# A change to a kernel

A Trainium2 kernel in raw Bass. Each change is traced through the code before it is run; then its result is given, and at the end why.

## The inputs

From the reference program:

~~~python
D_MODEL = 1024
BATCH = 1
SEQ = 512
DEPTH = 1
DEC_BATCH = 8
DEC_SEQ = 4
PAST_LEN = 2048
PAGE_SIZE = 128
DN_HEADS = 8
DN_HEAD_DIM = 128
DN_WIDTH = DN_HEADS * DN_HEAD_DIM
CONV_W = 4
DN_CONV_CH = 3 * DN_WIDTH
DN_CHUNK = 64
NSA_HEADS = 16
NSA_KV_HEADS = 2
NSA_GROUP = NSA_HEADS // NSA_KV_HEADS
NSA_HEAD_DIM = 64
NSA_WIDTH = NSA_HEADS * NSA_HEAD_DIM
NSA_KV_WIDTH = NSA_KV_HEADS * NSA_HEAD_DIM
CMP_BLOCK = 32
CMP_STRIDE = 16
CMP_RATIO = CMP_BLOCK // CMP_STRIDE
SLC_BLOCK = 64
N_SELECT = 16
WINDOW = 512
Q_BLOCK = 64
N_EXPERTS = 64
TOP_K = 6
N_GROUPS = 8
TOPK_GROUPS = 4
D_EXPERT = 256
D_SHARED = 256
ROUTED_SCALE = 2.5
MOE_BLOCK = 128
D_IN_PROJ = 4 * DN_WIDTH + 2 * DN_HEADS + NSA_WIDTH + 6 * NSA_KV_WIDTH + 3 * NSA_HEADS + 2 * D_MODEL
DEEPNORM_ALPHA = (2.0 * DEPTH) ** 0.25
DEEPNORM_BETA = (8.0 * DEPTH) ** -0.25
LN_EPS = 1e-5
RMS_EPS = 1e-6
NEG = -1e30
FORCE_BONUS = 1e6
F32 = jnp.float32
kernel_name = 'hybrid_gdn_nsa_moe_deepnorm_step'
~~~

The reference program's inputs, by name, type and shape:

~~~text
x_prompt: float32 [1, 512, 1024]
x_sample: float32 [8, 4, 1024]
cache_cmp_kv: float32 [1, 160, 128, 2, 2, 64]
cache_slc_kv: float32 [1, 160, 128, 2, 2, 64]
cache_win_kv: float32 [1, 8, 512, 2, 2, 64]
state_delta_S: float32 [1, 8, 8, 128, 128]
state_delta_conv: float32 [1, 8, 3, 3072]
page_table: int32 [8, 16]
w_in: float32 [1, 1024, 8000]
dn_conv_w: float32 [1, 4, 3072]
dn_A_log: float32 [1, 8]
dn_dt_bias: float32 [1, 8]
dn_norm_w: float32 [1, 128]
nsa_cmp_w1: float32 [1, 2, 2048, 64]
nsa_cmp_pos: float32 [1, 2, 32, 64]
nsa_cmp_w2: float32 [1, 2, 64, 64]
w_out: float32 [1, 1024, 1024]
ln1_g: float32 [1, 1024]
ln1_b: float32 [1, 1024]
w_router: float32 [1, 1024, 64]
b_router: float32 [1, 64]
w_exp_gate: float32 [1, 64, 1024, 256]
w_exp_up: float32 [1, 64, 1024, 256]
w_exp_down: float32 [1, 64, 256, 1024]
w_sh_gate: float32 [1, 1024, 256]
w_sh_up: float32 [1, 1024, 256]
w_sh_down: float32 [1, 256, 1024]
ln2_g: float32 [1, 1024]
ln2_b: float32 [1, 1024]
~~~

## The kernel

This version passes the check below. Parts that the changes do not touch are left out, as marked.

~~~python
from contextlib import ExitStack
import numpy as np
import concourse.bass as bass
from concourse import mybir
D = 1024
NP_TOK = 512
NB, NT = 8, 4
NS_TOK = NB * NT
NTOK = NP_TOK + NS_TOK
PAST, PAGE, NPOOL = 2048, 128, 160
NPG = PAST // PAGE
H, DH = 8, 128
CH = 3 * H * DH
QH, KVH, G, HD = 16, 2, 8, 64
WIN = 512
NE, DE = 64, 256
ALPHA = 2.0 ** 0.25
NEG = -1e30
P = 128
KD = D // P
NTILE = 5
# ... lines 22 to 27 left out
NCMP_P = 31
NCMP_S = 127
NBLK = 33
TOP_K = 6
ROUTED_SCALE = 2.5
ARENA = 38720
FIXED = 3
WIDE = [0, 1, 2] + [7 + 5 * n for n in range(11)]
FAR = 8192
RING = 6
GRING = 20
# ... lines 39 to 124 left out
def build(nc, io):
# ... lines 126 to 128 left out
    AX = mybir.AxisListType
    ctx = ExitStack()
    with ctx:
        def sb(name, shape, dt=fp32):
            return ctx.enter_context(nc.sbuf_tensor(name, shape, dt))
        def sem(name):
            taken.append(nc.alloc_semaphore(name=f"{name}_{stage[0]}"))
            return taken[-1]
# ... lines 137 to 154 left out
        hT = sb("hT", [P, KD, NTOK])
        kvt = sb("kvt", [P, NTILE, KVW])
        ident = sb("ident", [P, P])
# ... lines 158 to 166 left out
        arena = sb("arena", [P, ARENA])
        psum = ctx.enter_context(nc.psum_tensor("bank", [P, 8 * 512], fp32))
        banks = [psum[:, i * 512:(i + 1) * 512] for i in range(8)]
# ... lines 170 to 182 left out
        b.at = ARENA - RING * D
        wh = [b(KD, P) for _ in range(RING)]
        b.at = 0
# ... lines 186 to 196 left out
        rn = b(2, NTOK)
        gb = b(2, NTILE, P)
        kbT = b(NTOK)
        eg = b(NTOK)
        qgT = b(NTOK)
# ... lines 202 to 218 left out
        oT = b(NTOK)
        sgz = b(2, NTOK)
        cg = b(3, 27)
        assert b.at <= ARENA - RING * D, b.at
        q = Carve()
        qA = q(QH, NP_TOK)
        mgB = q(8, NTOK)
# ... lines 226 to 232 left out
        low = q.at
        q.at = low
# ... lines 235 to 244 left out
        assert q.at <= ARENA - RING * D
# ... lines 246 to 249 left out
        assert q.at <= tail
        q.at = tail
# ... lines 252 to 256 left out
        assert q.at <= ARENA, q.at
        q.at = low
# ... lines 259 to 269 left out
        at = q.at
        PTp.append(q(2, 5 * 512))
        assert q.at <= few, (q.at, few)
        q.at = at
        cmp_bias = q(4, QH, NCMP_P)
        sc_c = q(2, QH, 32)
        assert q.at <= at + 5 * 1024
        bf16 = mybir.dt.bfloat16
        flat = [v.rearrange("p k n -> p (k n)") for v in (xT, qA)]
        q.at = low
# ... lines 280 to 285 left out
        assert q.at <= few, (q.at, few)
        q.at = few
# ... lines 288 to 294 left out
        assert q.at <= tail, (q.at, tail)
        q.at = tail
# ... lines 297 to 299 left out
        assert q.at <= ARENA, q.at
        pages_at = lambda v: v.rearrange("p (g c) -> p g c", c=512)
        early = arena[:, 8192 + 8 * NTOK + NTILE * QH * 3:][:, 0:4 * 512]
# ... lines 303 to 311 left out
        spare.at = 0
        spare_flat = kvt.rearrange("p t c -> p (t c)")
        def sp_(*shape):
            n = width(shape)
            ap = spare_flat[:, spare.at:spare.at + n]
            spare.at += n
            assert spare.at <= 4 * KVW, spare.at
# ... lines 319 to 357 left out
        d.at = KD * NTOK
        x1 = d(NTILE, D)
        lnw = d(4, D)
# ... lines 361 to 363 left out
        slots, slots_half, room, far = lists[:, 0:P], lists[:, P:2 * P], lists[:, 2 * P:2 * P + NE], lists[:, 2 * P + NE:]
        bnst = d(2, 6)
        lnst = d(4)
        keep_d = d.at
        wout = [v[:, 0:KD // 2 * D].rearrange("p (k n) -> p k n", n=D) for v in flat]
        wr = d(KD, NE)
        brow = d(NE)
        tokens = d(NTILE, 3)
        before8 = d(G, G)
        routing = d(2 * NE + 2)
        rt = [d(NTILE, NE) for _ in range(6)]
# ... lines 375 to 380 stand in the diff
        shd = d(2, D)
        shs = [d(DE) for _ in range(3)]
        loads_end = d.at
        d.at = keep_d + 4000
        d.at = loads_end - 2048 - 3 * DE - 4096
# ... lines 386 to 390 left out
        key = d(NE)
        perm = d(NE)
        ranks = d(2)
# ... lines 394 to 415 stand in the diff
        y_rows = nc.dram_tensor("y_rows", (NTOK * TOP_K, D), fp32).ap()
        tk = {n: sb(n, [P, NTILE, H]) for n in ("beta", "gg", "gcum", "bg", "kd", "glast", "hbeta", "tmpa", "tmpb", "tmpc")}
        hb = sb("hb", [P, 2, H])
        page_ids = sb("page_ids", [1, NB * NPG], mybir.dt.int32)
        page_all = sb("page_all", [P, NB * NPG], mybir.dt.int32)
        pair_ids = sb("pair_ids", [P, NGRP], mybir.dt.int32)
# ... lines 422 to 430 left out
        def tok(t):
            return (t * P, P if t < 4 else NS_TOK)
# ... lines 433 to 440 left out
        xt_banked = sem("xt_banked")
# ... lines 442 to 502 left out
        h_ready = sem("h_ready")
# ... lines 504 to 508 left out
        def _(sp):
            for t, (name, dst) in enumerate((("ident", ident[:, :]), ("tri", tri[:, :]), ("tri_s", tri_s[:, :]),
# ... lines 511 to 515 left out
            w = io["w_in"][0].rearrange("(k p) n -> p k n", p=P)
# ... lines 517 to 540 left out
            blocks = [COL_QKV, COL_QKV + D, COL_QKV + 2 * D, COL_Z, COL_MG]
# ... lines 542 to 576 left out
        def _(pe):
            mm, tr = nc.tensor.matmul, nc.tensor.transpose
            pe.wait_ge(consts_in, 16 * 7)
            pe.wait_ge(x_in, 32)
            for t in range(NTILE):
                _, n = tok(t)
                for half in range(2):
# ... lines 584 to 586 left out
                    for k in range(4):
                        last = tr(banks[i % 2][:, k * P:k * P + n], xrow[0:n, t, (4 * half + k) * P:(4 * half + k + 1) * P],
                                  ident[0:n, 0:n])
                    last.then_inc(xt_banked, 1)
            pe.wait_ge(xt_ready, 2 * NTILE)
            pe.wait_ge(wkv_in, 32)
            for t in range(NTILE):
                t0, n = tok(t)
# ... lines 595 to 610 left out
            tr(banks[5][:, 0:96], y[0:96, 0, 0:P], ident[0:96, 0:96]).then_inc(cw_banked, 1)
# ... lines 612 to 637 left out
            def delta(h):
# ... lines 639 to 675 left out
                tr(b6[0:32, P:2 * P], act[:, 2, S0:], ident[:, :]).then_inc(tok_banked, 1)
# ... lines 677 to 692 left out
                tr(b6[0:32, 0:32], U[0:32, 4, 0:32], ident[0:32, 0:32]).then_inc(t_banked, 1)
# ... lines 694 to 761 left out
        def _(sc):
            actv = nc.scalar.activation
            step = Steps(sc, act_step)
            for t in range(NTILE):
                t0, n = tok(t)
                for half in range(2):
                    i = 2 * t + half
                    sc.wait_ge(xt_banked, i + 1)
# ... lines 770 to 825 left out
            def delta(h):
# ... lines 827 to 834 left out
                if h >= 1:
                    sc.wait_ge(h_ready, h)
# ... lines 837 to 1185 left out
        def _(pe):
            mm, tr = nc.tensor.matmul, nc.tensor.transpose
# ... lines 1188 to 1401 left out
            def acc_turned(job):
                pe.wait_ge(od_saved, job + 1)
                bank = turn_bank()
                tr(bank[0:HD, 0:P], acc[:, SAMPLE_JOBS[job][0]], ident[:, :]).then_inc(tr_banked, 1)
            def kept_turned(job):
# ... lines 1407 to 1409 left out
                tr(bank[0:32, 0:P], kept[:, pair % 2, 0:32], ident[:, :]).then_inc(tr_banked, 1)
# ... lines 1411 to 1720 left out
        def _(pool):
# ... lines 1722 to 1727 left out
            for g in range(NGRP):
# ... lines 1729 to 1731 left out
                nc.gpsimd.indirect_dma_start(out=ring[:, g % GRING], out_offset=None, in_=pair_pool,
                                             in_offset=bass.IndirectOffsetOnAxis(ap=pair_ids[:, g:g + 1], axis=0),
                                             bounds_check=NPOOL * 64 - 1, oob_is_err=False).then_inc(page_in[g % GRING], 16)
            slc_pool = io["cache_slc_kv"][0].rearrange("n (j b) s h d -> (n j) (b s h d)", b=2)
            def page_pair(seq, g):
                nc.gpsimd.indirect_dma_start(out=seq_rows[seq][g], out_offset=None, in_=slc_pool,
                                             in_offset=bass.IndirectOffsetOnAxis(ap=pair_ids[:, seq * 8 + g:seq * 8 + g + 1], axis=0),
                                             bounds_check=NPOOL * 64 - 1, oob_is_err=False).then_inc(slc_in[seq], 16)
# ... lines 1740 to 1769 left out
        def _(dve):
# ... lines 1771 to 1826 left out
            wide = lambda v: v.rearrange("p (h o) -> p h o", o=1).to_broadcast([P, QH, NCMP_P])
            def cmp_max(t):
# ... lines 1829 to 1835 left out
                step(V.tensor_tensor(live, live, wide(cst[t % 2]), ALU.subtract), cs_max)
            def cmp_share(t):
                live, c = sc_c[:, t % 2, :, 0:NCMP_P], cst[t % 2]
                dve.wait_ge(cs_exp, t + 1)
                step(V.tensor_reduce(c, live, AX.X, ALU.add))
                step(V.reciprocal(c, c))
                step(V.scalar_tensor_tensor(c, c, cmp_any[:, t:t + 1], g4[:, t, :, 0], ALU.mult, ALU.mult))
                step(V.tensor_tensor(live, live, wide(c), ALU.mult), cs_ready)
# ... lines 1844 to 1892 left out
            def merge(p):
                dve.wait_ge(vals_banked, p + 1)
                step(V.tensor_tensor(mgB[:, p, 0:NP_TOK], banks[6], mgB[:, p, 0:NP_TOK], ALU.mult), acc_used)
                V.tensor_tensor(hT[:, p, 0:NP_TOK], hT[:, p, 0:NP_TOK], mgB[:, p, 0:NP_TOK], ALU.add)
# ... lines 1897 to 1932 left out
            def job_max(job):
# ... lines 1934 to 1952 left out
                V.tensor_reduce(neg_s[:, b:b + 1], low_s[:, b, 0:nc_ + 1], AX.X, ALU.min).then_inc(sd_max, 1)
# ... lines 1954 to 1985 left out
            step(V.tensor_reduce(gate, g3.rearrange("p a (h b) -> p a b h", b=3), AX.X, ALU.add))
# ... lines 1987 to 2002 left out
            step(V.tensor_tensor(hT[:, :, NP_TOK:], hT[:, :, NP_TOK:], mgB[:, :, NP_TOK:], ALU.add), of_ready)
# ... lines 2004 to 2010 left out
        sh_in = sem("sh_in")
        o_banked = sem("o_banked")
        res_ready = sem("res_ready")
# ... lines 2014 to 2020 stand in the diff
        sc_exp = sem("sc_exp")
        lg_saved = sem("lg_saved")
        mask_ready = sem("mask_ready")
# ... lines 2024 to 2030 left out
        first_in = sem("first_in")
# ... lines 2032 to 2041 left out
        def _(sp):
            sp.dma_start(x1[:, 0:4, :], io["x_prompt"][0].rearrange("(t p) d -> p t d", p=P)).then_inc(d_in, 16)
            sp.dma_start(x1[0:NS_TOK, 4, :], io["x_sample"].rearrange("b t d -> (b t) d")).then_inc(d_in, 16)
            for n, name in enumerate(("ln1_g", "ln1_b", "ln2_g", "ln2_b")):
                sp.dma_start(lnw[:, n], io[name].to_broadcast([P, D])).then_inc(d_in, 16)
            sp.dma_start(wr, io["w_router"][0].rearrange("(k p) n -> p k n", p=P)).then_inc(r_in, 16)
            sp.dma_start(brow, io["b_router"].to_broadcast([P, NE])).then_inc(r_in, 16)
            sp.dma_start(before8, io["before8"].rearrange("p (a b) -> p a b", a=G)).then_inc(r_in, 16)
            sp.dma_start(tokens, io["tokens"].rearrange("p (t c) -> p t c", c=3)).then_inc(r_in, 16)
            sp.dma_start(routing, io["routing"]).then_inc(r_in, 16)
            sp.dma_start(lists, io["lists"]).then_inc(r_in, 16)
            sp.dma_start(shgu[:, :, 0:DE], io["w_sh_gate"][0].rearrange("(k p) n -> p k n", p=P)).then_inc(sh_in, 16)
            sp.dma_start(shgu[:, :, DE:], io["w_sh_up"][0].rearrange("(k p) n -> p k n", p=P)).then_inc(sh_in, 16)
# ... lines 2055 to 2071 stand in the diff
            mm, tr = nc.tensor.matmul, nc.tensor.transpose
            for t in range(NTILE):
                t0, n = tok(t)
                if t >= 2:
                    pe.wait_ge(res_ready, 2 * (t - 1))
                for half in range(2):
                    for k in range(KD):
                        last = mm(banks[2 * (t % 2) + half][0:n, :], hT[:, k, t0:t0 + n], wout[k // 4][:, k % 4, half * 512:half * 512 + 512],
                                  start=(k == 0), stop=(k == KD - 1))
                last.then_inc(o_banked, 1)
            for t in range(NTILE):
                t0, n = tok(t)
                pe.wait_ge(x1_ready, t + 1)
                for half in range(2):
# ... lines 2086 to 2088 left out
                    for k in range(4):
                        last = tr(banks[4 + i % 2][:, k * P:k * P + n], x1[0:n, t, (4 * half + k) * P:(4 * half + k + 1) * P], ident[0:n, 0:n])
# ... lines 2091 to 2093 left out
            for t in range(NTILE):
                t0, n = tok(t)
                for k in range(KD):
                    last = mm(banks[6][0:n, t * NE:(t + 1) * NE], xT[:, k, t0:t0 + n], wr[:, k], start=(k == 0), stop=(k == KD - 1))
            last.then_inc(lg_banked, 1)
            pe.wait_ge(sh_in, 48)
            for t in range(NTILE):
                t0, n = tok(t)
                if t >= 1:
                    pe.wait_ge(s_h_ready, t)
                for k in range(KD):
                    last = mm(banks[0][0:n, :], xT[:, k, t0:t0 + n], shgu[:, k], start=(k == 0), stop=(k == KD - 1))
                last.then_inc(s_gu_banked, 1)
                pe.wait_ge(s_h_ready, t + 1)
                for f in range(2):
                    last = tr(banks[1][:, f * P:f * P + n], shs[1][0:n, f * P:f * P + P], ident[0:n, 0:n])
# ... lines 2110 to 2126 left out
            for t in range(NTILE):
                last = tr(banks[4 + t // 4][:, t % 4 * P:t % 4 * P + P], maskg[:, t].rearrange("p a e -> p (a e)"), ident[:, :])
# ... lines 2129 to 2141 left out
                last = mm(banks[7][:, 320:384], ones[:, :], mask[:, u], start=(u == 0), stop=(u == 4))
            last.then_inc(pos_banked, 1)
        @block.scalar
# ... lines 2145 to 2155 stand in the diff
                    i = 2 * t + half
                    sc.wait_ge(x1t_banked, i + 1)
                    actv(xT[:, 4 * half:4 * half + 4, t0:t0 + n], banks[4 + i % 2][:, :].rearrange("p (k n) -> p k n", k=4)[:, :, 0:n],
# ... lines 2159 to 2161 left out
            for t in range(NTILE):
                n = tok(t)[1]
                sc.wait_ge(s_gu_banked, t + 1)
                actv(shs[0][0:n], banks[0][0:n, 0:DE], ACT.Silu).then_inc(s_sg_ready, 1)
# ... lines 2166 to 2172 left out
        def _(dve):
# ... lines 2174 to 2176 left out
            def norm(t, i, gain, done):
                n = tok(t)[1]
                for half in range(2):
                    step(V.bn_stats(bnst[0:n, half], x1[0:n, t, half * 512:half * 512 + 512]))
                step(V.bn_aggr(lnst[0:n, 0:2], bnst[0:n]), var_ready)
                dve.wait_ge(rstd_ready, i + 1)
                step(V.tensor_scalar(x1[0:n, t], x1[0:n, t], lnst[0:n, 0:1], lnst[0:n, 3:4], ALU.subtract, ALU.mult))
                step(V.tensor_tensor(x1[0:n, t], x1[0:n, t], lnw[0:n, gain], ALU.mult))
                step(V.tensor_tensor(x1[0:n, t], x1[0:n, t], lnw[0:n, gain + 1], ALU.add), done)
            for t in range(NTILE):
                n = tok(t)[1]
                dve.wait_ge(o_banked, t + 1)
                for half in range(2):
                    cs = slice(half * 512, half * 512 + 512)
                    step(V.scalar_tensor_tensor(x1[0:n, t, cs], x1[0:n, t, cs], ALPHA, banks[2 * (t % 2) + half][0:n, :], ALU.mult, ALU.add), res_ready)
                norm(t, t, 0, x1_ready)
            dve.wait_ge(lg_banked, 1)
            dve.wait_ge(r_in, 96)
            score, sel_, tmp, tmp2, pre, pre2 = rt
            mask = sel_
# ... lines 2197 to 2203 stand in the diff
                dve.wait_ge(s_sg_ready, t + 1)
                step(V.tensor_tensor(shs[1][0:n], shs[0][0:n], banks[0][0:n, DE:], ALU.mult), s_h_ready)
                dve.wait_ge(s_y_banked, t + 1)
                for half in range(2):
                    cs = slice(half * 512, half * 512 + 512)
                    step(V.scalar_tensor_tensor(x1[0:n, t, cs], x1[0:n, t, cs], ALPHA, banks[2 + half][0:n, :], ALU.mult, ALU.add), s_y_added)
# ... lines 2210 to 2213 left out
            for t in range(NTILE):
                for g in range(G):
# ... lines 2216 to 2218 left out
            wide = gs.rearrange("p t (o i) -> p t o i", o=1).to_broadcast([P, NTILE, G, G])
            tall = gs.rearrange("p t (j o) -> p t j o", o=1).to_broadcast([P, NTILE, G, G])
            step(V.tensor_tensor(gr[0], wide, tall, ALU.is_gt))
            step(V.tensor_tensor(gr[1], wide, tall, ALU.is_equal))
            step(V.tensor_tensor(gr[1], gr[1], before8.rearrange("p (o j) i -> p o j i", o=1).to_broadcast([P, NTILE, G, G]), ALU.mult))
            step(V.tensor_tensor(gr[0], gr[0], gr[1], ALU.add))
            step(V.tensor_reduce(gs, gr[0], AX.X, ALU.add))
            step(V.tensor_scalar(gs, gs, 3.5, NEG, ALU.is_gt, ALU.mult))
            eight = lambda v: v.rearrange("p t (g j) -> p (t g) j", j=8)
            step(V.tensor_tensor(eight(sel_), eight(sel_), gs.rearrange("p t (g o) -> p (t g) o", o=1).to_broadcast([P, NTILE * G, 8]), ALU.add))
# ... lines 2229 to 2232 left out
            step(V.tensor_reduce(cnt, tmp, AX.X, ALU.add))
# ... lines 2234 to 2246 left out
            step(V.tensor_reduce(cnt, G_, AX.X, ALU.add))
# ... lines 2248 to 2263 left out
            step(V.tensor_reduce(ranks[:, 1:2], key, AX.X, ALU.add))
# ... lines 2265 to 2286 left out
            step(V.tensor_reduce(cnt[0:1, 0:1], key[0:1], AX.X, ALU.max))
            step(V.tensor_scalar(over_i[0:1, 0:1], cnt[0:1, 0:1], 0.0, None, ALU.is_gt))
        block_ctx.close()
# ... lines 2290 to 2296 stand in the diff
        onehot_ready = sem("onehot_ready")
        list_banked = sem("list_banked")
        vals_ready = sem("vals_ready")
        list_ready = sem("list_ready")
        xt_banked = sem("xt_banked")
# ... lines 2302 to 2305 left out
        h_ready = sem("h_ready")
        ht_banked = sem("ht_banked")
        ht_saved = sem("ht_saved")
        y_banked = sem("y_banked")
        ys_a = sem("ys_a")
# ... lines 2311 to 2316 stand in the diff
        def _(sp):
            def refill(i, b):
                sp.wait_ge(gu_banked, i + 1)
# ... lines 2320 to 2328 stand in the diff
            refill(NE - 4, 0)
        @block.gpsimd
        def _(pool):
            x1_halves = x1_rows.rearrange("n (h d) -> (n h) d", h=2)
# ... lines 2333 to 2345 stand in the diff
                if wide:
# ... lines 2347 to 2365 stand in the diff
        @block.tensor
        def _(pe):
            mm, tr = nc.tensor.matmul, nc.tensor.transpose
            def make_list(i):
                pe.wait_ge(onehot_ready, i + 1)
                if i >= 1:
                    pe.wait_ge(vals_ready, i)
                for t in range(NTILE):
# ... lines 2374 to 2385 stand in the diff
                if i >= 3:
                    pe.wait_ge(we_in[b], 32 * (i // 3))
                pe.wait_ge(xt_saved_a, i + 1)
                if i >= 1:
                    pe.wait_ge(h_ready, i)
                if i in WIDE:
# ... lines 2392 to 2402 stand in the diff
                if i >= 1:
                    pe.wait_ge(ht_saved, i)
                for f in range(2):
                    if i in WIDE:
                        last = tr(banks[3][:, f * P:(f + 1) * P], hid[:, f * P:(f + 1) * P], ident[:, :])
                    else:
                        last = tr(banks[3][:, f * 64:(f + 1) * 64], hid[64:P, f * P:(f + 1) * P], ident[64:P, 64:P])
                last.then_inc(ht_banked, 1)
            def down(i):
                b = i % 3
                if i >= 3:
                    pe.wait_ge(wd_in[b], 16 * (i // 3))
# ... lines 2415 to 2418 left out
                for f in range(2):
                    for n in range(2):
                        cols = slice(n * 512, n * 512 + 512)
                        if i in WIDE:
                            last = mm(banks[4 + n], hidT[:, f], wde[b][:, f, cols], start=(f == 0), stop=(f == 1))
                        else:
# ... lines 2425 to 2432 stand in the diff
                if i >= 1:
                    down(i - 1)
# ... lines 2435 to 2442 stand in the diff
            actv = nc.scalar.activation
            def save_rows(i):
                sc.wait_ge(xt_banked, i + 1)
                actv(xgT[:, 0:4], banks[0].rearrange("p (k n) -> p k n", k=4), ACT.Copy).then_inc(xt_saved_a, 1)
            def save_out(i):
                sc.wait_ge(y_banked, i + 1)
                if i >= 2:
                    sc.wait_ge(y_out[i % 2], 16 * (i // 2))
                actv(ys[i % 2][:, 0:512], banks[4] if i in WIDE else banks[4 + i % 2], ACT.Copy).then_inc(ys_a, 1)
            save_rows(0)
            for i in range(NE):
                sc.wait_ge(gu_banked, i + 1)
                if i >= 1:
                    sc.wait_ge(h_ready, i)
                if i in WIDE:
                    actv(sg, banks[2][:, 0:DE], ACT.Silu).then_inc(sg_ready, 1)
                else:
                    actv(sg[64:P], banks[2][0:64, 0:DE], ACT.Silu).then_inc(sg_ready, 1)
# ... lines 2461 to 2469 left out
        def _(dve):
            V = nc.vector
            def match(i):
                if i >= 2:
                    dve.wait_ge(list_banked, i - 1)
                which = slots if i in WIDE else slots_half
                V.tensor_tensor(onehot[i % 2], which.rearrange("p (o s) -> p o s", o=1).to_broadcast([P, NTILE, P]),
# ... lines 2477 to 2490 stand in the diff
            def save_out(i):
                dve.wait_ge(y_banked, i + 1)
                if i >= 2:
# ... lines 2494 to 2520 stand in the diff
        xg_in = sem("xg_in")
        y_out = sem("y_out")
        pool_turns = sem("pool_turns")
# ... lines 2524 to 2528 left out
        vals_ready = sem("vals_ready")
        room_used = sem("room_used")
        list_ready = sem("list_ready")
        xt_banked = sem("xt_banked")
# ... lines 2533 to 2535 left out
        h_ready = sem("h_ready")
# ... lines 2537 to 2542 left out
        PASSES = (NTOK + P - 1) // P - 1
        def for_each_expert(eng, expert, before=None):
# ... lines 2545 to 2549 left out
                    with eng.Fori(0, NE) as e:
                        expert(e, r * NE + e + 1)
        @block.sync
# ... lines 2553 to 2561 stand in the diff
        @block.gpsimd
        def _(pool):
            def expert(e, n):
                pool.wait_ge(list_ready, n)
                pool.sem_inc(pool_turns, 1)
                nc.gpsimd.indirect_dma_start(out=xg[0], out_offset=None, in_=x1_rows,
                                             in_offset=bass.IndirectOffsetOnAxis(ap=rows_i[:, 0, 0:1], axis=0),
                                             bounds_check=NTOK - 1, oob_is_err=False).then_inc(xg_in, 16)
                pool.wait_ge(ys_ready, n)
                pool.sem_inc(pool_turns, 1)
                nc.gpsimd.indirect_dma_start(out=y_rows, out_offset=bass.IndirectOffsetOnAxis(ap=rows_i[:, 0, 1:2], axis=0),
                                             in_=ys[0], in_offset=None,
                                             bounds_check=NTOK * TOP_K - 1, oob_is_err=False).then_inc(y_out, 16)
                pool.wait_ge(y_out, n * 16)
# ... lines 2576 to 2578 left out
        def _(pe):
            mm, tr = nc.tensor.matmul, nc.tensor.transpose
            def expert(e, n):
                pe.wait_ge(onehot_ready, n)
                for t in range(NTILE):
                    last = mm(banks[7][:, 0:9], onehot[0][:, t], Rb[:, t, :, bass.ds(e, 1)].rearrange("p c o -> p (c o)"),
                              start=(t == 0), stop=(t == NTILE - 1))
                last.then_inc(list_banked, 1)
                pe.wait_ge(xg_in, n * 16)
                for k in range(KD):
                    last = tr(banks[k // 4][:, k % 4 * P:(k % 4 + 1) * P], xg[0][:, k * P:(k + 1) * P], ident[:, :])
                last.then_inc(xt_banked, 1)
# ... lines 2591 to 2597 stand in the diff
                    last = tr(banks[3][:, f * P:(f + 1) * P], hid[:, f * P:(f + 1) * P], ident[:, :])
                last.then_inc(ht_banked, 1)
                pe.wait_ge(ht_saved, n)
                for half in range(2):
                    for f in range(2):
                        last = mm(banks[4 + half][:, :], hidT[:, f], wde[0][:, f, half * 512:half * 512 + 512], start=(f == 0), stop=(f == 1))
# ... lines 2604 to 2606 left out
        def _(sc):
            actv = nc.scalar.activation
            def expert(e, n):
                sc.wait_ge(xt_banked, n)
                actv(xgT[:, 0:4], banks[0][:, :].rearrange("p (k n) -> p k n", k=4), ACT.Copy)
                actv(xgT[:, 4:8], banks[1][:, :].rearrange("p (k n) -> p k n", k=4), ACT.Copy).then_inc(xt_saved, 1)
                sc.wait_ge(gu_banked, n)
                actv(sg, banks[2][:, 0:DE], ACT.Silu).then_inc(sg_ready, 1)
# ... lines 2615 to 2618 left out
        def _(dve):
# ... lines 2620 to 2624 left out
            def expert(e, n):
                V.tensor_tensor(onehot[0], slots.rearrange("p (o s) -> p o s", o=1).to_broadcast([P, NTILE, P]),
                                pos[:, :, bass.ds(e, 1)].to_broadcast([P, NTILE, P]), ALU.is_equal).then_inc(onehot_ready, 1)
                dve.wait_ge(list_banked, n)
                V.tensor_reduce(vals[:, 0], banks[7][:, 0:9].rearrange("p (a c) -> p c a", a=3), AX.X, ALU.add).then_inc(vals_ready, 1)
                dve.wait_ge(vals_ready, n)
# ... lines 2631 to 2637 stand in the diff
                dve.wait_ge(y_out, n * 16)
                dve.sem_inc(dve_turns, 1)
            V.tensor_tensor(pos, pos, room.rearrange("p (o e) -> p o e", o=1).to_broadcast([P, NTILE, NE]), ALU.subtract).then_inc(room_used, 1)
# ... lines 2641 to 2657 left out
        def _(sp):
            def store(t):
                sp.wait_ge(out_ready, t + 1)
                dst = io["out0"][0, t * P:(t + 1) * P] if t < 4 else io["out1"].rearrange("b t d -> (b t) d")
                sp.dma_start(dst, x1[0:tok(t)[1], t]).then_inc(out_done, 16)
            for t in range(NTILE):
                t0, n = tok(t)
                if t >= 2:
                    store(t - 2)
                sp.dma_start(y6[t % 2][0:n], y_view[t0:t0 + n]).then_inc(y_in[t % 2], 16)
# ... lines 2668 to 2671 left out
        def _(sc):
            actv = nc.scalar.activation
            step = Steps(sc, act_step)
            for t in range(NTILE):
                n = tok(t)[1]
# ... lines 2677 to 2680 left out
        def _(dve):
            step = Steps(dve, dve_step)
            V = nc.vector
            def norm(t, i, gain, done):
                n = tok(t)[1]
                for half in range(2):
                    step(V.bn_stats(bnst[0:n, half], x1[0:n, t, half * 512:half * 512 + 512]))
                step(V.bn_aggr(lnst[0:n, 0:2], bnst[0:n]), var_ready)
                dve.wait_ge(rstd_ready, i + 1)
                step(V.tensor_scalar(x1[0:n, t], x1[0:n, t], lnst[0:n, 0:1], lnst[0:n, 3:4], ALU.subtract, ALU.mult))
                step(V.tensor_tensor(x1[0:n, t], x1[0:n, t], lnw[0:n, gain], ALU.mult))
                step(V.tensor_tensor(x1[0:n, t], x1[0:n, t], lnw[0:n, gain + 1], ALU.add), done)
            for t in range(NTILE):
                n = tok(t)[1]
# ... lines 2695 to 2697 left out
                for k in range(3):
                    step(V.tensor_tensor(x1[0:n, t], x1[0:n, t], y[0:n, k], ALU.add))
                norm(t, t, 2, out_ready)
        block_ctx.close()
INS = ["x_prompt", "x_sample", "cache_cmp_kv", "cache_slc_kv", "cache_win_kv", "state_delta_S", "state_delta_conv",
       "page_table", "w_in", "dn_conv_w", "dn_A_log", "dn_dt_bias", "dn_norm_w", "nsa_cmp_w1", "nsa_cmp_pos", "nsa_cmp_w2",
       "w_out", "ln1_g", "ln1_b", "w_router", "b_router", "w_exp_gate", "w_exp_up", "w_exp_down",
       "w_sh_gate", "w_sh_up", "w_sh_down", "ln2_g", "ln2_b"]
KV = (2, KVH, HD)
OUTS = [(1, NP_TOK, D), (NB, NT, D),
# ... lines 2708 to 2713 left out
    arrays, io = {}, {}
# ... lines 2715 to 2718 left out
        io[name] = nc.dram_tensor(f"in_{name}", v.shape, mybir.dt.from_np(v.dtype), kind="ExternalInput").ap()
# ... lines 2720 to 2724 left out
~~~

## The check

Each version is built for the chip and then run in the instruction-level simulator with its race detector on. The run must end, and the outputs must be finite and agree with the reference within bounds. A version can fail by a data race, a semaphore race, a deadlock, NaN or inf, wrong values, a read of memory that it has not written, or a refusal by the build. The simulator fills memory that was never written with NaN and refuses most reads of bytes that still belong to an earlier tile.

## Change 1, to the kernel above

~~~diff
--- before.py
+++ after.py
@@ -375,6 +375,8 @@
         m8 = d(NTILE, G, 8)
         gs = d(NTILE, G)
         gr = [d(NTILE, G, G) for _ in range(2)]
+        stage_at = d.at - 5 * NTILE * NE - NTILE * G * 8 - NTILE * G - 2 * NTILE * G * G
+        x1p = [arena[:, stage_at + n * D:stage_at + n * D + D] for n in range(2)]
         v8 = d(NTILE, 8)
         cnt = d(NTILE)
         shgu = d(KD, 2 * DE)
@@ -394,22 +396,22 @@
         assert d.at <= loads_end - 2048 - 3 * DE
         d.at = ARENA - 2 * (KD * 2 * DE + 2 * D)
         assert loads_end <= d.at, (loads_end, d.at)
-        wgu = [d(KD, 2 * DE), d(KD, 2 * DE), hT.rearrange("p k n -> p (k n)")[:, 0:KD * 2 * DE].rearrange("p (k n) -> p k n", k=KD)]
+        wgu = [d(2, KD, DE), d(2, KD, DE), hT.rearrange("p k n -> p (k n)")[:, 0:KD * 2 * DE].rearrange("p (a k n) -> p a k n", a=2, k=KD)]
         wde = [d(2, D), d(2, D), spare_flat[:, 0:2 * D].rearrange("p (k n) -> p k n", k=2)]
         d.at = keep_d
         onehot = [d(NTILE * P // 2).bitcast(bf16).rearrange("p (t s) -> p t s", t=NTILE) for _ in range(2)]
-        xg = [d(D), d(D)]
+        xg = [d(D), d(D), d(D)]
         xgT = d(KD, P)
         sg = d(DE)
         hid = d(DE)
         hidT = d(2, P)
         ys = [d(D), d(D)]
-        vals = d(4, 3)
+        vals = d(6, 3)
         assert d.at <= ARENA - 2 * (KD * 2 * DE + 2 * D)
         d.at = keep_d
         y6 = [d(TOP_K, D), d(TOP_K, D)]
         assert d.at <= ARENA
-        rows_i = sb("rows_i", [P, 4, 2], mybir.dt.int32)
+        rows_i = sb("rows_i", [P, 6, 2], mybir.dt.int32)
         over_i = sb("over_i", [1, 1], mybir.dt.int32)
         expert_ids = sb("expert_ids", [1, NE], mybir.dt.int32)
         x1_rows = nc.dram_tensor("x1_rows", (NTOK, D), fp32).ap()
@@ -2014,7 +2016,8 @@
         var_ready = sem("var_ready")
         rstd_ready = sem("rstd_ready")
         x1_ready = sem("x1_ready")
-        x1_out = sem("x1_out")
+        x1p_ready = sem("x1p_ready")
+        x1_out = [sem("x1_out0"), sem("x1_out1")]
         x1t_banked = sem("x1t_banked")
         x1t_ready = sem("x1t_ready")
         lg_banked = sem("lg_banked")
@@ -2055,17 +2058,18 @@
             sp.dma_start(shd, io["w_sh_down"][0].rearrange("(k p) n -> p k n", p=P)).then_inc(sh_in, 16)
             def first_weights(i):
                 for n, name in enumerate(("w_exp_gate", "w_exp_up")):
-                    sp.dma_start(wgu[i][:, :, n * DE:(n + 1) * DE], io[name][0, i].rearrange("(k p) n -> p k n", p=P)).then_inc(first_in, 16)
-                sp.dma_start(wde[i], io["w_exp_down"][0, i].rearrange("(k p) n -> p k n", p=P)).then_inc(first_in, 16)
+                    sp.dma_start(wgu[i][:, n], io[name][0, i].rearrange("(p k) n -> p k n", p=P)).then_inc(first_in, 16)
+                sp.dma_start(wde[i], io["w_exp_down"][0, i].rearrange("(p k) n -> p k n", p=P)).then_inc(first_in, 16)
             first_weights(0)
             first_weights(1)
             for t in range(NTILE):
                 t0, n = tok(t)
-                sp.wait_ge(x1_ready, t + 1)
-                sp.dma_start(x1_rows[t0:t0 + n], x1[0:n, t]).then_inc(x1_out, 16)
+                sp.wait_ge(x1p_ready, t + 1)
+                sp.dma_start(x1_rows[t0:t0 + n], x1p[t % 2][0:n]).then_inc(x1_out[t % 2], 16)
             sp.wait_ge(o_banked, NTILE)
             first_weights(2)
-            sp.wait_ge(x1_out, 16 * NTILE)
+            sp.wait_ge(x1_out[0], 16 * 3)
+            sp.wait_ge(x1_out[1], 16 * 2)
             sp.wait_ge(first_in, 16 * 9)
         @block.tensor
         def _(pe):
@@ -2145,11 +2149,20 @@
         def _(sc):
             actv = nc.scalar.activation
             step = Steps(sc, act_step)
+            def reorder(t):
+                n = tok(t)[1]
+                sc.wait_ge(x1_ready, t + 1)
+                if t >= 2:
+                    sc.wait_ge(x1_out[t % 2], 16 * (t // 2))
+                actv(x1p[t % 2][0:n].rearrange("p (k q) -> p k q", k=KD), x1[0:n, t].rearrange("p (q k) -> p k q", k=KD), ACT.Copy).then_inc(x1p_ready, 1)
             for t in range(NTILE):
                 n = tok(t)[1]
                 sc.wait_ge(var_ready, t + 1)
                 step(actv(lnst[0:n, 2:3], lnst[0:n, 1:2], ACT.Ln, bias=eps[0:n, 1:2]))
                 actv(lnst[0:n, 3:4], lnst[0:n, 2:3], ACT.Exp, scale=-0.5).then_inc(rstd_ready, 1)
+                if t >= 1:
+                    reorder(t - 1)
+            reorder(NTILE - 1)
             for t in range(NTILE):
                 t0, n = tok(t)
                 for half in range(2):
@@ -2197,7 +2210,8 @@
             step(V.memset(score[:, 4], 0.0))
             step(V.tensor_copy(score[:, 0:4], banks[6][:, 0:4 * NE].rearrange("p (t e) -> p t e", e=NE)))
             step(V.tensor_copy(score[0:NS_TOK, 4], banks[6][0:NS_TOK, 4 * NE:5 * NE]), lg_saved)
-            dve.wait_ge(x1_out, 16 * NTILE)
+            dve.wait_ge(x1_out[0], 16 * 3)
+            dve.wait_ge(x1_out[1], 16 * 2)
             for t in range(NTILE):
                 n = tok(t)[1]
                 dve.wait_ge(s_gu_banked, t + 1)
@@ -2290,7 +2304,7 @@
         end_block()
         we_in = [sem(f"we_in{n}") for n in range(3)]
         wd_in = [sem(f"wd_in{n}") for n in range(3)]
-        xg_in = [sem("xg_in0"), sem("xg_in1")]
+        xg_in = [sem(f"xg_in{n}") for n in range(3)]
         y_out = [sem("y_out0"), sem("y_out1")]
         xg_zeroed = sem("xg_zeroed")
         pool_turns = sem("pool_turns")
@@ -2311,6 +2325,8 @@
         ys_v = sem("ys_v")
         block_ctx = ExitStack()
         block = block_ctx.enter_context(nc.Block())
+        by_pair = lambda v: v.rearrange("p (q f) -> p q f", f=2)
+        by_row = lambda v: v.rearrange("p (f q) -> p q f", f=2)
         def wide_before(i):
             return len([w for w in WIDE if w < i])
         @block.sync
@@ -2320,9 +2336,9 @@
                 e = sp.value_load(expert_ids[0:1, bass.ds(i + 3, 1)], min_val=0, max_val=NE - 1)
                 one = bass.ds(e, 1)
                 for n, name in enumerate(("w_exp_gate", "w_exp_up")):
-                    sp.dma_start(wgu[b][:, :, n * DE:(n + 1) * DE], io[name][0, one].rearrange("o (k p) n -> p (o k) n", p=P)).then_inc(we_in[b], 16)
+                    sp.dma_start(wgu[b][:, n], io[name][0, one].rearrange("o (p k) n -> p (o k) n", p=P)).then_inc(we_in[b], 16)
                 sp.wait_ge(y_banked, i + 1)
-                sp.dma_start(wde[b], io["w_exp_down"][0, one].rearrange("o (k p) n -> p (o k) n", p=P)).then_inc(wd_in[b], 16)
+                sp.dma_start(wde[b], io["w_exp_down"][0, one].rearrange("o (p k) n -> p (o k) n", p=P)).then_inc(wd_in[b], 16)
             with sp.Fori(0, (NE - 3) // 3) as it:
                 for b in range(3):
                     refill(3 * it + b, b)
@@ -2333,13 +2349,13 @@
             y_halves = y_rows.rearrange("n (h d) -> (n h) d", h=2)
             def gather(i):
                 pool.wait_ge(list_ready, i + 1)
-                if i >= 2:
-                    pool.wait_ge(xt_banked, i - 1)
+                if i >= 3:
+                    pool.wait_ge(xt_banked, i - 2)
                 pool.sem_inc(pool_turns, 1)
                 wide = i in WIDE
-                nc.gpsimd.indirect_dma_start(out=xg[i % 2] if wide else xg[i % 2][:, 0:512], out_offset=None, in_=x1_rows if wide else x1_halves,
-                                             in_offset=bass.IndirectOffsetOnAxis(ap=rows_i[:, i % 4, 0:1], axis=0),
-                                             bounds_check=NTOK * (1 if wide else 2) - 1, oob_is_err=False).then_inc(xg_in[i % 2], 16)
+                nc.gpsimd.indirect_dma_start(out=xg[i % 3] if wide else xg[i % 3][:, 0:512], out_offset=None, in_=x1_rows if wide else x1_halves,
+                                             in_offset=bass.IndirectOffsetOnAxis(ap=rows_i[:, i % 6, 0:1], axis=0),
+                                             bounds_check=NTOK * (1 if wide else 2) - 1, oob_is_err=False).then_inc(xg_in[i % 3], 16)
             def scatter(i):
                 pool.wait_ge(ys_a, i + 1)
                 wide = i in WIDE
@@ -2347,19 +2363,19 @@
                     pool.wait_ge(ys_v, wide_before(i) + 1)
                 pool.sem_inc(pool_turns, 1)
                 nc.gpsimd.indirect_dma_start(out=y_rows if wide else y_halves,
-                                             out_offset=bass.IndirectOffsetOnAxis(ap=rows_i[:, i % 4, 1:2], axis=0),
+                                             out_offset=bass.IndirectOffsetOnAxis(ap=rows_i[:, i % 6, 1:2], axis=0),
                                              in_=ys[i % 2] if wide else ys[i % 2][:, 0:512], in_offset=None,
                                              bounds_check=NTOK * TOP_K * (1 if wide else 2) - 1, oob_is_err=False).then_inc(y_out[i % 2], 16)
-            for u in range(2):
+            for u in range(3):
                 nc.gpsimd.memset(xg[u], 0.0).then_inc(xg_zeroed, 1)
-            pool.wait_ge(xg_zeroed, 2)
-            gather(0)
-            gather(1)
+            pool.wait_ge(xg_zeroed, 3)
+            for i in range(3):
+                gather(i)
             for i in range(NE):
                 if i >= 1:
                     scatter(i - 1)
-                if i + 2 < NE:
-                    gather(i + 2)
+                if i + 3 < NE:
+                    gather(i + 3)
             scatter(NE - 1)
             pool.wait_ge(y_out[0], 16 * NE // 2)
             pool.wait_ge(y_out[1], 16 * NE // 2)
@@ -2374,12 +2390,12 @@
                     last = mm(banks[7][:, 0:9], onehot[i % 2][:, t], Rb[:, t, :, i], start=(t == 0), stop=(t == NTILE - 1))
                 last.then_inc(list_banked, 1)
             def turn(i):
-                pe.wait_ge(xg_in[i % 2], 16 * (i // 2 + 1))
+                pe.wait_ge(xg_in[i % 3], 16 * (i // 3 + 1))
                 if i >= 1:
                     pe.wait_ge(xt_saved_a, i)
                     pe.wait_ge(xt_saved_v, max(wide_before(i), 1))
                 for k in range(KD if i in WIDE else 4):
-                    last = tr(banks[k // 4][:, k % 4 * P:(k % 4 + 1) * P], xg[i % 2][:, k * P:(k + 1) * P], ident[:, :])
+                    last = tr(banks[k // 4][:, k % 4 * P:(k % 4 + 1) * P], xg[i % 3][:, k * P:(k + 1) * P], ident[:, :])
                 last.then_inc(xt_banked, 1)
             def gate_up(i):
                 b = i % 3
@@ -2392,11 +2408,11 @@
                     pe.wait_ge(xt_saved_v, wide_before(i) + 1)
                 for k in range(KD):
                     if i in WIDE:
-                        last = mm(banks[2], xgT[:, k], wgu[b][:, k], start=(k == 0), stop=(k == KD - 1))
+                        last = mm(banks[2].rearrange("p (a n) -> p a n", a=2), xgT[:, k], wgu[b][:, :, k], start=(k == 0), stop=(k == KD - 1))
                     else:
                         for n in range(2):
                             last = mm(banks[2][n * 64:n * 64 + 64, 0:DE], xgT[:, k % 4, k // 4 * 64:k // 4 * 64 + 64],
-                                      wgu[b][:, k, n * DE:n * DE + DE], start=(k == 0), stop=(k == KD - 1))
+                                      wgu[b][:, n, k], start=(k == 0), stop=(k == KD - 1))
                 last.then_inc(gu_banked, 1)
             def turn_hidden(i):
                 pe.wait_ge(h_ready, i + 1)
@@ -2425,8 +2441,8 @@
                             last = mm(banks[4 + i % 2][n * 64:n * 64 + 64, :], hidT[:, 0, f * 64:f * 64 + 64], wde[b][:, f, cols],
                                       start=(f == 0), stop=(f == 1))
                 last.then_inc(y_banked, 1)
-            make_list(0)
-            make_list(1)
+            for i in range(3):
+                make_list(i)
             turn(0)
             for i in range(NE):
                 gate_up(i)
@@ -2435,8 +2451,8 @@
                 turn_hidden(i)
                 if i + 1 < NE:
                     turn(i + 1)
-                if i + 2 < NE:
-                    make_list(i + 2)
+                if i + 3 < NE:
+                    make_list(i + 3)
             down(NE - 1)
         @block.scalar
         def _(sc):
@@ -2477,14 +2493,14 @@
                                 pos[:, :, i:i + 1].to_broadcast([P, NTILE, P]), ALU.is_equal).then_inc(onehot_ready, 1)
             def keep_list(i):
                 dve.wait_ge(list_banked, i + 1)
-                if i >= 4:
-                    dve.wait_ge(y_out[i % 2], 16 * (i // 2 - 1))
-                V.tensor_reduce(vals[:, i % 4], banks[7][:, 0:9].rearrange("p (a c) -> p c a", a=3), AX.X, ALU.add).then_inc(vals_ready, 1)
+                if i >= 6:
+                    dve.wait_ge(y_out[i % 2], 16 * (i // 2 - 2))
+                V.tensor_reduce(vals[:, i % 6], banks[7][:, 0:9].rearrange("p (a c) -> p c a", a=3), AX.X, ALU.add).then_inc(vals_ready, 1)
                 dve.wait_ge(vals_ready, i + 1)
                 if i in WIDE:
-                    V.tensor_scalar(rows_i[:, i % 4], vals[:, i % 4, 0:2], -0.5, FAR / 2.0, ALU.mult, ALU.add).then_inc(list_ready, 1)
+                    V.tensor_scalar(rows_i[:, i % 6], vals[:, i % 6, 0:2], -0.5, FAR / 2.0, ALU.mult, ALU.add).then_inc(list_ready, 1)
                 else:
-                    V.tensor_scalar(rows_i[:, i % 4], vals[:, i % 4, 0:2], -1.0, far, ALU.mult, ALU.add).then_inc(list_ready, 1)
+                    V.tensor_scalar(rows_i[:, i % 6], vals[:, i % 6, 0:2], -1.0, far, ALU.mult, ALU.add).then_inc(list_ready, 1)
             def save_rows(i):
                 dve.wait_ge(xt_banked, i + 1)
                 V.tensor_copy(xgT[:, 4:8], banks[1].rearrange("p (k n) -> p k n", k=4)).then_inc(xt_saved_v, 1)
@@ -2494,27 +2510,28 @@
                     dve.wait_ge(y_out[i % 2], 16 * (i // 2))
                 V.tensor_copy(ys[i % 2][:, 512:], banks[5]).then_inc(ys_v, 1)
             match(0)
-            keep_list(0)
             match(1)
-            keep_list(1)
-            match(2)
+            for i in range(3):
+                keep_list(i)
+                match(i + 2)
             save_rows(0)
             for i in range(NE):
                 dve.wait_ge(sg_ready, i + 1)
                 if i >= 1:
                     dve.wait_ge(ht_banked, i)
                 if i in WIDE:
-                    V.scalar_tensor_tensor(hid, sg, vals[:, i % 4, 2:3], banks[2][:, DE:], ALU.mult, ALU.mult).then_inc(h_ready, 1)
+                    V.scalar_tensor_tensor(by_row(hid), by_pair(sg), vals[:, i % 6, 2:3], by_pair(banks[2][:, DE:]), ALU.mult, ALU.mult).then_inc(h_ready, 1)
                 else:
-                    V.scalar_tensor_tensor(hid[64:P], sg[64:P], vals[64:P, i % 4, 2:3], banks[2][64:P, 0:DE], ALU.mult, ALU.mult).then_inc(h_ready, 1)
+                    V.scalar_tensor_tensor(by_row(hid[64:P]), by_pair(sg[64:P]), vals[64:P, i % 6, 2:3], by_pair(banks[2][64:P, 0:DE]),
+                                           ALU.mult, ALU.mult).then_inc(h_ready, 1)
                 if i >= 1 and i - 1 in WIDE:
                     save_out(i - 1)
                 if i + 1 in WIDE:
                     save_rows(i + 1)
                 if i + 3 < NE:
-                    match(i + 3)
-                if i + 2 < NE:
-                    keep_list(i + 2)
+                    keep_list(i + 3)
+                if i + 5 < NE:
+                    match(i + 5)
         block_ctx.close()
         end_block()
         w_in = sem("w_in")
@@ -2553,9 +2570,9 @@
         def _(sp):
             def expert(e, n):
                 one = bass.ds(sp.value_load(expert_ids[0:1, bass.ds(e, 1)], min_val=0, max_val=NE - 1), 1)
-                sp.dma_start(wgu[0][:, :, 0:DE], io["w_exp_gate"][0, one].rearrange("o (k p) n -> p (o k) n", p=P)).then_inc(w_in, 16)
-                sp.dma_start(wgu[0][:, :, DE:], io["w_exp_up"][0, one].rearrange("o (k p) n -> p (o k) n", p=P)).then_inc(w_in, 16)
-                sp.dma_start(wde[0], io["w_exp_down"][0, one].rearrange("o (k p) n -> p (o k) n", p=P)).then_inc(w_in, 16)
+                sp.dma_start(wgu[0][:, 0], io["w_exp_gate"][0, one].rearrange("o (p k) n -> p (o k) n", p=P)).then_inc(w_in, 16)
+                sp.dma_start(wgu[0][:, 1], io["w_exp_up"][0, one].rearrange("o (p k) n -> p (o k) n", p=P)).then_inc(w_in, 16)
+                sp.dma_start(wde[0], io["w_exp_down"][0, one].rearrange("o (p k) n -> p (o k) n", p=P)).then_inc(w_in, 16)
                 sp.wait_ge(y_banked, n)
                 sp.sem_inc(sp_turns, 1)
             for_each_expert(sp, expert)
@@ -2591,7 +2608,7 @@
                 pe.wait_ge(w_in, n * 48)
                 pe.wait_ge(xt_saved, n)
                 for k in range(KD):
-                    last = mm(banks[2][:, :], xgT[:, k], wgu[0][:, k], start=(k == 0), stop=(k == KD - 1))
+                    last = mm(banks[2].rearrange("p (a n) -> p a n", a=2), xgT[:, k], wgu[0][:, :, k], start=(k == 0), stop=(k == KD - 1))
                 last.then_inc(gu_banked, 1)
                 pe.wait_ge(h_ready, n)
                 for f in range(2):
@@ -2631,7 +2648,7 @@
                 V.tensor_scalar(rows_i[:, 0], vals[:, 0, 0:2], -0.5, FAR / 2.0, ALU.mult, ALU.add).then_inc(list_ready, 1)
                 dve.wait_ge(sg_ready, n)
                 dve.wait_ge(list_ready, n)
-                V.scalar_tensor_tensor(hid, sg, vals[:, 0, 2:3], banks[2][:, DE:], ALU.mult, ALU.mult).then_inc(h_ready, 1)
+                V.scalar_tensor_tensor(by_row(hid), by_pair(sg), vals[:, 0, 2:3], by_pair(banks[2][:, DE:]), ALU.mult, ALU.mult).then_inc(h_ready, 1)
                 dve.wait_ge(y_banked, n)
                 V.tensor_copy(ys[0][:, 0:512], banks[4][:, :])
                 V.tensor_copy(ys[0][:, 512:], banks[5][:, :]).then_inc(ys_ready, 1)
~~~

### Trace

1. The hunks in order.
 - Arena: `stage_at` and `x1p`, two 1024-word tiles laid over scratch.
 - Buffers: `wgu` becomes (2, KD, DE), `xg` three slots, `vals` and `rows_i` six.
 - Semaphores: `x1p_ready` is new and `x1_out` becomes a pair.
 - SP: expert weights load as "(p k) n", and `x1_rows` is stored from `x1p`.
 - ACT: `reorder(t)`. DVE: waits on both `x1_out`.
 - Expert block: `xg_in` by three, `by_pair`/`by_row`, refill loads, Pool gathers three ahead, PE turn, gate_up and make_list, DVE keep_list and hidden product.
 - Overflow block: loads, matmul and hidden product.

2. Where does `x1p` lie? After `rt` (6 x 320 words) come `m8` 320, `gs` 40 and `gr` 640. Subtracting 5 x 320 + 320 + 40 + 640 = 2600 from `d.at` gives the start of `rt[1]`. The two tiles take 2048 of those 2600 words. `rt[0]` (`score`), `wr`, `brow`, `tokens`, `routing` and `shgu` stay outside, so no DMA load lands there. DVE writes only `score` before `dve.wait_ge(x1_out[0], 16 * 3)` and `dve.wait_ge(x1_out[1], 16 * 2)`; `sel_`, `tmp` and the rest come later. The ACT lines 2159-2161 are left out, so an ACT write into that scratch cannot be excluded from print.

3. Can the staging counts go wrong? Even tiles 0, 2, 4 give 48 on `x1_out[0]`; odd tiles 1, 3 give 32 on `x1_out[1]`. `reorder(2)` and `reorder(3)` wait 16, `reorder(4)` waits 32. SP issues store 2 only after `x1p_ready` 3, which follows the wait for store 0. Thus no two stores in flight share a semaphore, the hazard the Trainium skill's DMA page names. The later DVE update of `x1` follows all stores and so all ACT reads. This closes.

4. Does `reorder` make a cycle? In trip t, ACT emits `rstd_ready` first, then `reorder(t - 1)` waits `x1_ready` t. DVE finishes norm(t-1) before it raises `var_ready` t+1, which ACT has already passed. SP has no compute wait before its stores. After the loop `reorder(4)` waits `x1_ready` 5, which DVE reaches without ACT's transpose copies. No cycle.

5. Values of the gate and up products. `reorder` puts x[q*8+k] at k*128+q. A wide gather turns block k into partition q, channel 8q+k. `"(p k) n -> p k n"` gives weight row 8p+k at [p, k]. They agree. A narrow gather takes halves of a row: half 0 holds k = 0..3, half 1 holds k = 4..7, matching `xgT[:, k % 4, k // 4 * 64 ...]`. The shared expert uses `xT`, turned from unpermuted `x1`, with its old weight layout.

6. Hidden values. `by_pair(sg)` reads channel 2q+f and `by_row(hid)` writes f*128+q. The transpose of block f gives partition q, channel 2q+f; `wde[p, f]` holds row 2p+f. The narrow form makes the same permutation on partitions 64 to 127, with `sg`, `vals` and `hid` all starting at 64. Only one tensor input is in PSUM, as the skill's PSUM page requires. The overflow block uses the same forms for load, matmul and product.

7. Shapes. `wgu[b][:, :, k]` is [128, 2, 256] and the output view of `banks[2]` is [128, 2, 256]: 512 fp32 columns, one bank. The up half remains at column 256. Narrow reads `wgu[b][:, n, k]`, 256 contiguous. The `hT` view uses 4096 of 8 x 544 = 4352 words. The loads fill [P, 8, 256] from [P, 8, 256].

8. Space. From `keep_d`, the load list totals 10662 words and passes `loads_end <= 26432`, so `keep_d <= 15770`. The expert buffers now total 640 + 3072 + 1024 + 256 + 256 + 256 + 2048 + 18 = 7570, ending by 23340, below 26432. The hidden declarations 386-390 are laid over `shgu`; any that outlives routing cannot be read here. `pos` and the lists are used later, and the visible `lists` family precedes `keep_d`.

9. List pipeline, first trips. DVE runs match 0, 1; keep 0, match 2; keep 1, match 3; keep 2, match 4. PE runs lists 0, 1, 2, then turn(0). match(4) needs `list_banked` 3, which keep 2 has waited. In trip 0, PE runs gate_up, turn_hidden, turn(1), make_list(3); onehot 4 and `vals_ready` 3 exist by then. DVE keep_list(3) needs `list_banked` 4 and comes after hid(0) and `save_rows(1)`, so PE can reach it. At trip i, match(i+5) needs `list_banked` i+4, waited by keep_list(i+3). The last are match(63) at trip 58 and keep_list(63) at trip 60. Bank 7 reuse is held by `vals_ready`.

10. Gathers. `gather(3)` waits `xt_banked` 1, the turn of expert 0 out of slot 0; `gather(63)` waits 61, turn(60). Turn 0 waits `xg_in[0]` 16, turn 3 waits 32, turn 63 waits 16*22; each slot has one gather in flight. All three slots are zeroed and `xg_zeroed` reaches 3 first, so rows skipped by bounds checking hold zeros or finite old rows.

11. Six-slot reuse. keep_list(6) waits `y_out[0]` 16, scatter 0; keep_list(7) waits `y_out[1]` 16, scatter 1; keep_list(63) waits 16*29, scatter 57. Could scatter 2 supply part of the first? It follows `ys_a` 3, and ACT's `save_out(2)` waited `y_out[0]` 16. `vals` slot 0 is last read by hid(0), which raises `h_ready` 1; PE waits for that in turn_hidden(0), before make_list(6), whose `list_banked` 7 keep_list(6) waits for. At DVE trip k, keep_list(k+3) needs scatter(k-3). That needs down(k-3), issued in PE trip k-2, and Pool gather(k), which needs keep_list(k) from DVE trip k-3. No back edge; the counts hold at every trip run here.

12. Weighing. Nothing printed fails. The riskiest new access is the `x1p` staging over `rt[1..5]`, closed for DVE by `dve.wait_ge(x1_out[0], 16 * 3)` and its pair, and for ACT's reuse by `sc.wait_ge(x1_out[t % 2], 16 * (t // 2))`. The residual doubt is the unprinted ACT score line and hidden scratch. The forecast is a pass.

Verdict before the run: it passes the check (chance of passing: 86 in 100).

### Result

The version passed the check. It also gave the right result on a Trainium2 chip.

## Why change 1 passed

A near version failed with a semaphore race:

~~~text
SemaphoreRace: Activation (I-10485) waits for semaphore $112 x1_out_2 >= 16, which can be met by SP (I-10126) (incremented it to 16) and also by SP (I-10128) (incremented it to 32): on hardware the wait may pass after either.
~~~

From that version to this one:

~~~diff
--- before.py
+++ after.py
@@ -2018,5 +2018,5 @@
         x1_ready = sem("x1_ready")
         x1p_ready = sem("x1p_ready")
-        x1_out = sem("x1_out")
+        x1_out = [sem("x1_out0"), sem("x1_out1")]
         x1t_banked = sem("x1t_banked")
         x1t_ready = sem("x1t_ready")
@@ -2066,8 +2066,9 @@
                 t0, n = tok(t)
                 sp.wait_ge(x1p_ready, t + 1)
-                sp.dma_start(x1_rows[t0:t0 + n], x1p[t % 2][0:n]).then_inc(x1_out, 16)
+                sp.dma_start(x1_rows[t0:t0 + n], x1p[t % 2][0:n]).then_inc(x1_out[t % 2], 16)
             sp.wait_ge(o_banked, NTILE)
             first_weights(2)
-            sp.wait_ge(x1_out, 16 * NTILE)
+            sp.wait_ge(x1_out[0], 16 * 3)
+            sp.wait_ge(x1_out[1], 16 * 2)
             sp.wait_ge(first_in, 16 * 9)
         @block.tensor
@@ -2153,5 +2154,5 @@
                 sc.wait_ge(x1_ready, t + 1)
                 if t >= 2:
-                    sc.wait_ge(x1_out, 16 * (t - 1))
+                    sc.wait_ge(x1_out[t % 2], 16 * (t // 2))
                 actv(x1p[t % 2][0:n].rearrange("p (k q) -> p k q", k=KD), x1[0:n, t].rearrange("p (q k) -> p k q", k=KD), ACT.Copy).then_inc(x1p_ready, 1)
             for t in range(NTILE):
@@ -2210,5 +2211,6 @@
             step(V.tensor_copy(score[:, 0:4], banks[6][:, 0:4 * NE].rearrange("p (t e) -> p t e", e=NE)))
             step(V.tensor_copy(score[0:NS_TOK, 4], banks[6][0:NS_TOK, 4 * NE:5 * NE]), lg_saved)
-            dve.wait_ge(x1_out, 16 * NTILE)
+            dve.wait_ge(x1_out[0], 16 * 3)
+            dve.wait_ge(x1_out[1], 16 * 2)
             for t in range(NTILE):
                 n = tok(t)[1]
~~~

The change stages each tile of x1 through two slots, `x1p[t % 2]`, so ACT must know that the store from a slot has finished before refilling it. That is where it could most easily have broken, and `sc.wait_ge(x1_out[t % 2], 16 * (t // 2))` keeps it right.

In the near version one `x1_out` counted every store and ACT waited `16 * (t - 1)`, which is 16 at t = 2. Nothing made SP finish store 0 before issuing store 1, because reorder(1) waits for no store. The message says the wait for 16 can be met by SP I-10126 or I-10128; likely these are stores 0 and 1. If store 1 supplies counts, ACT may overwrite slot 0 while store 0 still reads it.

With one semaphore per slot, `x1_out[0]` counts stores 0, 2 and 4. Store 2 needs `x1p_ready` 3, which reorder(2) raises only after 16, and store 4 follows 32 in the same way. `x1_out[1]` carries stores 1 and 3. DVE and SP then wait for 48 and 32.

The message shows the checker refusing a wait that a later increment can also meet; such an increment is safe when it is ordered after the wait or after the increments that the wait counted, and store 1 was ordered after neither. The Trainium skill's DMA page gives the chip's reason: in-flight DMAs sharing a semaphore can fill each other's count. The near version on a chip: not run.

The trace in hindsight. Step 3 decided it, and its counts recompute: 16, 16 and 32 for tiles 2, 3 and 4, then totals of 48 and 32.

Three phrases are false.
- Step 2, "DVE writes only `score`": DVE also writes `x1`, `bnst` and `lnst`, all outside the staging tiles.
- Step 4, "SP has no compute wait before its stores": each has `sp.wait_ge(x1p_ready, t + 1)`, which ACT raises. There is still no cycle, since the only store that reorder(t) waits for is store t - 2.
- Step 12, "over `rt[1..5]`": those are 1600 words, and the 2048 also cover `m8`, `gs` and 88 words of `gr`.

Steps 2 and 8 rested on left-out lines (the ACT score code, the hidden declarations). The pass shows no fault in them for this run.

To carry over. When a change sends DMA stores through alternating staging slots, check whether two stores can be in flight on one semaphore, and whether each refill's wait can be met by a store that is ordered neither after that wait nor after the stores that it counts.
